# A change to a kernel

A Trainium2 kernel in Tile for eight cores. Each change is traced through the code before it is run; then its result is given, and at the end why.

## The inputs

From the reference program:

~~~python
D_MODEL = 1024
BATCH = 1
SEQ = 512
DEPTH = 1
DEC_BATCH = 1
DEC_SEQ = 512
PAST_LEN = 128
GRID_W = 64
QBLK = 128
D_PLE = 256
EPS = 1e-6
H_A = 4
DH_A = 64
W_A = H_A * 2 * DH_A
H_B = 8
KV_B = 2
REP_B = H_B // KV_B
DH_B = 64
W_B = H_B * DH_B
ROPE_THETA = 10000.0
H_C = 8
DH_C = 64
W_C = H_C * DH_C
NA_ROWS = 8
NA_COLS = 16
T5_BUCKETS = 32
T5_MAX_DIST = 128
IN_SIZES = (
    2 * H_A * DH_A, 2 * H_A * DH_A, W_A, W_A,
    W_B, KV_B * DH_B, KV_B * DH_B, W_B,
    W_C, W_C, W_C, W_C,
    3 * D_MODEL,
)
IN_W = sum(IN_SIZES)
kernel_name = "hybrid_diff_gqa_natten_encoder"
_drawn_inputs = setup_float32
def setup_float32(seed: int = 0) -> dict:
    key = jax.random.key(0)
    ks = jax.random.split(key, 20)
    f32 = jnp.float32
    def nrm(k, shape, scale):
        return jax.random.normal(k, shape, f32) * scale
    return {
        "x_prompt": nrm(ks[0], (BATCH, SEQ, D_MODEL), 1.0),
        "x_sample": nrm(ks[1], (DEC_BATCH, DEC_SEQ, D_MODEL), 1.0),
        "p_prompt": nrm(ks[2], (DEPTH, BATCH, SEQ, D_PLE), 1.0),
        "p_sample": nrm(ks[3], (DEPTH, DEC_BATCH, DEC_SEQ, D_PLE), 1.0),
        "t5_table": nrm(ks[4], (T5_BUCKETS, 2 * H_A), 0.2),
        "pre_norm_g": 1.0 + nrm(ks[5], (DEPTH, D_MODEL), 0.1),
        "w_in": nrm(ks[6], (DEPTH, D_MODEL, IN_W), D_MODEL ** -0.5),
        "lambda_qk": nrm(ks[7], (DEPTH, 4, DH_A), 0.1),
        "subln_g": 1.0 + nrm(ks[8], (DEPTH, 2 * DH_A), 0.1),
        "q_norm_g": 1.0 + nrm(ks[9], (DEPTH, DH_B), 0.1),
        "k_norm_g": 1.0 + nrm(ks[10], (DEPTH, DH_B), 0.1),
        "na_rpb": nrm(ks[11], (DEPTH, H_C, 2 * NA_ROWS - 1, 2 * NA_COLS - 1), 0.2),
        "w_branch_a": nrm(ks[12], (DEPTH, W_A, D_MODEL), W_A ** -0.5),
        "w_branch_b": nrm(ks[13], (DEPTH, W_B, D_MODEL), W_B ** -0.5),
        "w_branch_c": nrm(ks[14], (DEPTH, W_C, D_MODEL), W_C ** -0.5),
        "w_out": nrm(ks[15], (DEPTH, D_MODEL, D_MODEL), D_MODEL ** -0.5),
        "post_norm_g": 1.0 + nrm(ks[16], (DEPTH, D_MODEL), 0.1),
        "w_ple_proj": nrm(ks[17], (DEPTH, D_PLE, D_MODEL), D_PLE ** -0.5),
        "w_ple_gate": nrm(ks[18], (DEPTH, D_MODEL, D_MODEL), D_MODEL ** -0.5),
    }
def setup_float32(seed=0):
    import zlib
    import numpy as np
    out = dict(_drawn_inputs(seed))
    spreads = {}
    factors = {'q_norm_g': 8.0, 'k_norm_g': 8.0, 'na_rpb': 3.795}
    for name, (base, spread) in spreads.items():
        noise = np.random.default_rng([zlib.crc32(name.encode()), seed]).standard_normal(out[name].shape)
        drawn = base * np.exp(spread * noise) if base else spread * noise
        out[name] = __import__('jax').numpy.asarray(drawn.astype(out[name].dtype))
    for name, factor in factors.items():
        out[name] = (out[name] * factor).astype(out[name].dtype)
    return out
def setup_inputs():
    return {k: jnp.asarray(v).astype(jnp.bfloat16) for k, v in setup_float32(0).items()}
~~~

## The kernel

This version passes the check below. Parts that the changes do not touch are left out, as marked.

~~~python
import math
import contextlib
import numpy as np
import concourse.bass as bass
from concourse import mybir
from concourse.kernels.custom_comms.operand import DstId, remote_transfer
from concourse.libnrt import PhysicalAddress, get_dma_mask_from_physical, logical_to_physical_core_id
BF = mybir.dt.bfloat16
F32 = mybir.dt.float32
ACTF = mybir.ActivationFunctionType
ALU = mybir.AluOpType
AX = mybir.AxisListType
GROUPS = [list(range(8))]
ENGINES = {
    mybir.EngineType.SP, mybir.EngineType.Pool, mybir.EngineType.PE, mybir.EngineType.DVE, mybir.EngineType.Activation,
}
EPS = 1e-6
NEG = -1e30
def input_shard_spec():
    return {}
def _t5_onehot():
    rel = np.arange(-511, 512)
# ... lines 23 to 34 left out
def _rope():
    t = np.arange(512)
    row, col = (t // 64).astype(np.float32), (t % 64).astype(np.float32)
    inv = np.float32(10000.0) ** (-np.arange(16, dtype=np.float32) / np.float32(16))
    ang = np.stack([row[:, None] * inv, col[:, None] * inv], axis=1)
    ang = np.stack([ang, ang], axis=2)
    cos, sin = np.cos(ang), np.sin(ang).copy()
    sin[:, :, 0, :] *= -1.0
    return cos.reshape(512, 64), sin.reshape(512, 64)
LINES = 8
def _route_to_rank0(arm):
    rank = arm.logical % 8
    node = arm.node_id_4 & 1
    first = arm.logical - rank
    target = logical_to_physical_core_id(first, node, trn_type="TRN2")
    legal = get_dma_mask_from_physical(arm.pa.phys, target)
    use = [e for e in range(16) if legal >> e & 1][-LINES:]
    assert len(use) == LINES and target // 8 == arm.pa.phys // 8
    return rank, PhysicalAddress.from_phys(target), sum(1 << e for e in use)
def _np_bf16(a):
    return np.asarray(a).astype(mybir.dt.np(BF))
def kernel(tc, ins, outs):
# ... lines 57 to 75 left out
    scr_a = nc.dram_tensor("scr_a", [2, 1024], BF)
    scr_c = nc.dram_tensor("scr_c", [2, 576], BF)
# ... lines 78 to 83 left out
    ):
        warm = cp.tile([128, 1], F32, name="warm")
        nc.vector.memset(warm[:], 0.0)
        nc.scalar.activation(warm[:], warm[:], ACTF.Exp)
        ident = cp.tile([128, 128], BF, name="ident")
        nc.scalar.dma_start(out=ident[:], in_=ident_d[:, :])
        xt = cp.tile([128, 4, 1024], BF, name="xt", tag="s0")
        x_parts = [slice(0, 1), slice(1, 2), slice(2, 4)]
        x_loads = [[], []]
        for r in x_parts:
            for loads, src, cond in zip(x_loads, (xp, xs), (s == 0, s != 0)):
                loads.append(
                    nc.sync.dma_start(
                        out=xt[:, r, :],
# ... lines 98 to 102 left out
        def reads_x(ins, rb):
            for loads in x_loads:
                tc.add_manual_dep(
                    ins, loads[min(rb, 2)].name,
                    mybir.DependencyInfo(mybir.DependencyClass.Sync, mybir.DependencyReason.DATA),
                )
        t5t = cp.tile([32, 2], BF, name="t5t")
        oh = cp.tile([32, 1024], BF, name="oh", tag="thg")
        preg = cp.tile([128, 8], BF, name="preg")
        gq = cp.tile([128, 4, 64], BF, name="gq")
        rope = cp.tile([128, 2, 4, 64], F32, name="rope", tag="mT")
        cmask = cp.tile([128, 3, 32], BF, name="cmask")
        lam_in = cp.tile([128, 4, 64], BF, name="lam_in")
        sgc = cp.tile([128, 1], BF, name="sgc")
        fb = cp.tile([128, 2, 8, 32], BF, name="fb")
        fbm = cp.tile([128, 3, 2, 8, 32], BF, name="fbm")
        v = cp.tile([128, 4, 3, 66], BF, name="v")
        vC = cp.tile([128, 5, 2, 66], BF, name="vC")
        vT = cp.tile([128, 5, 8, 16], BF, name="vT")
        ckT = cp.tile([128, 8, 80], BF, name="ckT")
        identf = cp.tile([128, 128], F32, name="identf")
        nhalf = cp.tile([128, 16], F32, name="nhalf")
        preg32 = cp.tile([128, 8], F32, name="preg32")
        prow = cp.tile([8, 128], BF, name="prow", tag="x1T")
        tz = cp.tile([128, 2, 896], BF, name="tz")
        relb = cp.tile([2, 1024], BF, name="relb", tag="xon")
        tcols = [j * 128, 512 + j * 128, 3328 + j * 128, 3840 + j * 128, 1536 + j * 128, 2816 + j * 128, 4864 + j * 128, 4352 + j * 128]
        wTall = cp.tile([128, 8, 8, 128], BF, name="wTall", tag="s1")
        wT = [wTall[:, i] for i in range(8)]
        wV = cp.tile([128, 8, 384], BF, name="wV", tag="s2")
        xo = cp.tile([128, 1024], BF, name="xo")
        po = cp.tile([128, 256], BF, name="po")
        def wslice(col, n):
            return w_in[0, :, bass.ds(col, n)].rearrange("(k p) n -> p k n", p=128)
        def ldT(i):
            nc.sync.dma_start(out=wT[i], in_=wslice(tcols[i], 128))
        def rsqrt(out, in_, n):
            nc.gpsimd.tensor_tensor(out=out, in0=in_, in1=nhalf[:, 0:n], op=ALU.pow)
        ssq = cp.tile([128, 8], F32, name="ssq")
        rx = cp.tile([128, 8], F32, name="rx")
        hT = cp.tile([128, 8, 512], BF, name="hT", tag="s3")
        def row_factor(src, i, eng):
            junk = wk.tile([128, 1024], BF, name="junk")
            if eng:
                r = nc.scalar.activation(junk[:], src, ACTF.Square, accum_out=ssq[:, i:i + 1])
            else:
                r = nc.vector.tensor_tensor_reduce(
                    out=junk[:], in0=src, in1=src, scale=1.0, scalar=0.0, op0=ALU.mult, op1=ALU.add,
                    accum_out=ssq[:, i:i + 1],
                )
            if i < 4:
                reads_x(r.ins, i)
        def rsqrt_rows(a, b):
            nc.vector.tensor_scalar(
                out=ssq[:, a:b], in0=ssq[:, a:b], scalar1=1.0 / 1024, scalar2=EPS, op0=ALU.mult, op1=ALU.add
            )
            rsqrt(rx[:, a:b], ssq[:, a:b], b - a)
        flip = [0]
        def evac(out, in_):
            flip[0] ^= 1
            if flip[0]:
                nc.scalar.copy(out=out, in_=in_)
            else:
                nc.vector.tensor_copy(out=out, in_=in_)
        def x_half(rb, kg):
            tp = ps.tile([128, 4, 128], BF, name="tp0", tag=["tp", "S", "o", "pj"][rb], bufs=2)
            for k in range(4):
                t = nc.tensor.transpose(tp[:, k, :], xt[:, rb, (kg * 4 + k) * 128:(kg * 4 + k + 1) * 128], ident[:])
                reads_x(t.ins, rb)
            return tp
        def x_out(rb, kg, tp, act):
            rows = slice(rb * 128, (rb + 1) * 128)
            if act:
                for k in range(4 * kg, 4 * kg + 4):
                    nc.scalar.activation(hT[:, k, rows], tp[:, k - 4 * kg, :], ACTF.Copy, scale=preg32[:, k:k + 1])
            else:
                nc.vector.tensor_tensor(
                    out=hT[:, kg * 4:kg * 4 + 4, rows], in0=tp[:],
                    in1=preg[:, kg * 4:kg * 4 + 4].unsqueeze(2).to_broadcast([128, 4, 128]), op=ALU.mult,
                )
        RB = cp.tile([128, 512], F32, name="RB", tag="x1T")
        bqk = cp.tile([128, 4, 192], F32, name="bqk", tag="x1")
        bk, bq = bqk[:, :, 0:64], bqk[:, :, 64:192]
        def token_proj(rb, part):
            p = ps.tile([128, 512], F32, name="pj", bufs=2)
# ... lines 188 to 200 left out
        def projT(i):
            p = ps.tile([128, 512], F32, name="pj", bufs=2)
            for k in range(8):
                nc.tensor.matmul(p[:], lhsT=wT[i][:, k, :], rhs=hT[:, k, :], start=(k == 0), stop=(k == 7))
            return p
        def proj_halves(i, then):
            p = ps.tile([128, 512], F32, name="pj", bufs=2)
            for k in range(8):
                nc.tensor.matmul(p[:], lhsT=wT[i][:, k, :], rhs=hT[:, k, :], start=(k == 0), stop=(k == 7))
                if k == 3:
                    yield
            then(p)
            yield
        def evac_qk(p, scale, name, rev=0):
            t = cp.tile([128, 512], BF, name=name)
            o, a, r = t[:], p[:], RB[:]
            if rev:
                o, a, r = (z.rearrange("p (a b) -> p a b", b=rev) for z in (o, a, r))
                o = o[:, :, ::-1]
            nc.vector.scalar_tensor_tensor(out=o, in0=a, scalar=scale, in1=r, op0=ALU.mult, op1=ALU.mult)
            return t
        def evac_cq(p):
            t = cp.tile([128, 512], BF, name="cqT")
            o = t[:].rearrange("p (q r i) -> p r q i", q=4, r=8)[:, ::-1, :, ::-1]
            a, r = (z[:].rearrange("p (r q i) -> p r q i", q=4, r=8) for z in (p, RB))
            for qb in range(4):
                nc.vector.scalar_tensor_tensor(
                    out=o[:, :, qb], in0=a[:, :, qb], scalar=0.125, in1=r[:, :, qb], op0=ALU.mult, op1=ALU.mult
                )
            return t
        def evac_ck(p):
            a, r = (z[:].rearrange("p (r c) -> p r c", r=8) for z in (p, RB))
            nc.vector.tensor_tensor(out=ckT[:, :, 8:72], in0=a, in1=r, op=ALU.mult)
            return ckT
        def evac_cv(p):
            a, r = (z[:].rearrange("p (r c) -> p r c", r=8) for z in (p, RB))
            for g in range(5):
                m = slice(8 if g == 0 else 0, 8 if g == 4 else 16)
                c = slice(16 * g - 8 + m.start, 16 * g - 8 + m.stop)
                nc.vector.tensor_tensor(out=vT[:, g, :, m], in0=a[:, :, c], in1=r[:, :, c], op=ALU.mult)
        def cv_turn():
            tp = ps.tile([128, 5, 128], BF, name="tp", bufs=2)
            for g in range(5):
                nc.tensor.transpose(tp[:, g, :], vT[:, g].rearrange("p r m -> p (r m)"), ident[:])
            nc.vector.tensor_copy(out=vC[:, :, :, 0:64], in_=tp[:].rearrange("p g (h d) -> p g h d", h=2))
        ysend = [cp.tile([128, 512], BF, name=f"ysend{b}") for b in range(3)]
        yrecv = [cp.tile([128, 8, 64], BF, name=f"yrecv{b}") for b in range(3)]
        gT = [None] * 3
        def gate(b, p):
            gx = wk.tile([128, 512], BF, name="gx")
            nc.vector.tensor_tensor(out=gx[:], in0=p[:], in1=RB[:], op=ALU.mult)
            th = wk.tile([128, 512], BF, name="th")
            nc.scalar.activation(th[:], gx[:], ACTF.Tanh, scale=0.5)
            g = cp.tile([128, 512], BF, name=f"gT{b}")
            nc.vector.scalar_tensor_tensor(out=g[:], in0=th[:], scalar=1.0, in1=gx[:], op0=ALU.add, op1=ALU.mult)
            if b == 0:
                nc.vector.tensor_scalar(out=g[:], in0=g[:], scalar1=sg4[:], scalar2=None, op0=ALU.mult)
            gT[b] = g
        with tc.manual_schedule(engines=ENGINES):
            zeros = wk.tile([128, 512], BF, name="junk2")
            nc.vector.memset(zeros[:], 0.0)
            def keep_busy(n):
                idle = ps.tile([128, 512], F32, name="idle", tag="o", bufs=2)
                for _ in range(n):
                    nc.tensor.matmul(idle[:], lhsT=zeros[:, 0:128], rhs=zeros[:], start=True, stop=True)
# ... lines 266 to 295 left out
            tp = ps.tile([128, 8], BF, name="tp0", tag="pj", bufs=2)
# ... lines 297 to 316 left out
            tabq = cp.tile([128, 2, 4, 64], F32, name="tabq", tag="wpe")
            tabk = cp.tile([128, 2, 4, 64], F32, name="tabk")
# ... lines 319 to 326 left out
            sqk = cp.tile([128, 4, 3], F32, name="sqk")
            rqk = cp.tile([128, 4, 3], F32, name="rqk")
            sq = cp.tile([128, 4, 192], F32, name="sq", tag="pe")
            k32 = cp.tile([128, 4, 64], F32, name="k32", tag="rpk")
            k2 = cp.tile([128, 4, 64], F32, name="k2", tag="rp2")
            q32 = cp.tile([128, 4, 2, 64], F32, name="q32", tag="wg5")
            q2 = cp.tile([128, 4, 2, 64], F32, name="q2", tag="wg4")
            kn = cp.tile([128, 4, 2, 64], BF, name="kn")
            qn = cp.tile([128, 4, 2, 2, 64], BF, name="qn", tag="yo0")
            def halves_of(ap, heads):
                return ap.rearrange("p (g h f) -> p g h f", h=2, f=16) if heads == 1 else ap.rearrange(
                    "p e (g h f) -> p e g h f", h=2, f=16
                )
            def swap_k(rb):
                xv, tv, sv = (halves_of(z, 1) for z in (bk[:, rb], k2[:, rb], tabk[:, 1, rb]))
                for hh in range(2):
                    nc.gpsimd.tensor_tensor(out=tv[:, :, hh, :], in0=xv[:, :, 1 - hh, :], in1=sv[:, :, hh, :], op=ALU.mult)
            def swap_q(rb):
                xv, tv = (halves_of(z, 2) for z in (bq[:, rb].rearrange("p (e d) -> p e d", e=2), q2[:, rb]))
                sv = halves_of(tabq[:, 1, rb], 1)
                for hh in range(2):
                    nc.vector.tensor_tensor(
                        out=tv[:, :, :, hh, :], in0=xv[:, :, :, 1 - hh, :],
                        in1=sv[:, :, hh, :].unsqueeze(1).to_broadcast([128, 2, 2, 16]), op=ALU.mult,
                    )
# ... lines 352 to 377 left out
            rps = ps.tile([128, 512], F32, name="o", tag="o", bufs=2)
# ... lines 379 to 384 left out
            relp = [ps.tile([2, 512], F32, name="S", bufs=2) for _ in range(2)]
# ... lines 386 to 393 left out
            pk = []
            akT_steps = proj_halves(1, pk.append)
            next(akT_steps)
            def tok2T(src, name, act=True):
                tp = ps.tile([128, 4, 128], BF, name="tp", bufs=2)
                for rb in range(4):
                    nc.tensor.transpose(tp[:, rb, :], src(rb), ident[:])
                t = cp.tile([128, 512], BF, name=name)
                if act:
                    nc.scalar.copy(out=t[:], in_=tp[:].rearrange("p a d -> p (a d)"))
                else:
                    nc.vector.tensor_copy(out=t[:], in_=tp[:].rearrange("p a d -> p (a d)"))
                return t
# ... lines 407 to 412 left out
        wg = [cp.tile([128, 8, 512], BF, name=f"wg{c}", tag="s0" if c == 0 else f"wg{c}") for c in range(6)]
        wb = cp.tile([128, 12, 1024], BF, name="wb")
        with tc.manual_schedule(engines={mybir.EngineType.SP, mybir.EngineType.Pool}):
# ... lines 416 to 433 left out
            def load(out, in_):
                big.append(nc.sync.dma_start(out=out, in_=in_).ins)
                if len(big) > 2:
                    tc.add_manual_dep(
                        big[-1], big[-3].name,
                        mybir.DependencyInfo(mybir.DependencyClass.Sync, mybir.DependencyReason.DATA),
                    )
# ... lines 441 to 447 left out
            lprod = cp.tile([128, 2, 64], F32, name="lprod")
            lamv = lam_in[:].rearrange("p (a b) d -> p a b d", a=2)
            nc.gpsimd.tensor_tensor(out=lprod[:], in0=lamv[:, :, 0, :], in1=lamv[:, :, 1, :], op=ALU.mult)
            lsum = cp.tile([128, 2], F32, name="lsum")
            nc.vector.reduce_sum(out=lsum[:], in_=lprod[:], axis=AX.X)
            lexp = cp.tile([128, 2], F32, name="lexp")
            nc.scalar.activation(lexp[:], lsum[:], ACTF.Exp)
            nlam = cp.tile([128, 1], F32, name="nlam")
# ... lines 456 to 458 left out
            sg4 = cp.tile([128, 1], F32, name="sg4")
            nc.vector.tensor_scalar(out=sg4[:], in0=sgc[:], scalar1=0.4, scalar2=None, op0=ALU.mult)
            at = {}
            def softmax(S, bias_ap, total=None, scale=1.0, window=False):
                nmx = wk.tile([128, 1], F32, name="nmx", bufs=6)
                P = wk.tile([128, 512], BF, name="P", bufs=6)
                if window:
                    t = wk.tile([128, 512], F32, name="t", tag="t", bufs=3)
# ... lines 467 to 474 left out
                elif bias_ap is not None:
                    t = wk.tile([128, 512], F32, name="t", tag="t", bufs=3)
# ... lines 477 to 486 left out
            def transposed(P, tag="tp", n=4):
                tp = ps.tile([128, 4, 128], BF, name="tp", tag=tag, bufs=2)
                for kb in range(n):
                    at["turn"] = nc.tensor.transpose(tp[:, kb, :], P[:, kb * 128:(kb + 1) * 128], ident[:])
                PT = wk.tile([128, 4, 128], BF, name="PT", bufs=3)
                at["PT"] = nc.vector.tensor_copy(out=PT[:, 0:n, :], in_=tp[:, 0:n, :])
                return PT
            def pv(PT, v, n, chunks=4):
                o = ps.tile([128, 512], F32, name="o", bufs=2)
                for kb in range(chunks):
                    at["pv"] = nc.tensor.matmul(
                        o[:, 0:n], lhsT=PT[:, kb, :], rhs=v(kb), start=(kb == 0), stop=(kb == chunks - 1)
                    )
                return o
            def finish(b, qb, yn):
                def rows(ap):
                    if b == 2:
                        return ap.rearrange("p (r q i) -> p r q i", q=4, r=8)[:, ::-1, qb, ::-1]
                    ap = ap[:, qb * 128:(qb + 1) * 128]
                    return ap if b == 1 else ap[:, ::-1]
                tp = ps.tile([128, 4, 128], BF, name="tp", bufs=2)
# ... lines 508 to 512 left out
                )
            def exchange(cc, b):
                inc = cc.remote_dma_broadcast_einops(
                    yrecv[b][:], ysend[b][:], remote_sem=cc.sems[b], rearrange="R p (S r) -> S p R r", sizes={"r": 64}
                )
                cc.wait_inc(cc.sems[b], inc, acquire=[yrecv[b][:]])
            class TileA:
                def __init__(self, qb, m):
                    self.qb, self.m = qb, m
                def scores(self):
                    m, qb = self.m, self.qb
                    S = ps.tile([128, 512], F32, name="S", bufs=2)
                    i = nc.tensor.matmul(
                        S[:], lhsT=aqT[m * 64:(m + 1) * 64, qb * 128:(qb + 1) * 128], rhs=akT[m * 64:(m + 1) * 64, :],
                        start=True, stop=True,
                    )
                    off = 384 - 128 * qb
                    self.l = wk.tile([128, 1], F32, name="rl", bufs=6)
                    self.P = softmax(S, tz[:, m, off:off + 512], self.l[:])
                    heads_a[qb, m] = self
                    return i
                def turn(self):
                    if self.m == 0:
                        return
                    first = heads_a[self.qb, 0]
                    c = wk.tile([128, 1], F32, name="c")
                    nc.vector.reciprocal(out=c[:], in_=self.l[:])
                    nc.vector.scalar_tensor_tensor(
                        out=c[:], in0=c[:], scalar=first.l[:], in1=nlam[:], op0=ALU.mult, op1=ALU.mult
                    )
                    both = wk.tile([128, 512], BF, name="both")
                    nc.vector.scalar_tensor_tensor(
                        out=both[:], in0=self.P[:], scalar=c[:], in1=first.P[:], op0=ALU.mult, op1=ALU.add
                    )
                    self.PT = transposed(both)
                def values(self):
                    if self.m == 0:
                        return
                    o = pv(self.PT, lambda kb: v[:, kb, 0:2, 0:64], 128)
                    rl = wk.tile([128, 1], F32, name="rl", bufs=6)
                    nc.vector.reciprocal(out=rl[:], in_=heads_a[self.qb, 0].l[:])
                    y = wk.tile([128, 128], F32, name="y")
                    nc.scalar.activation(y[:], o[:, 0:128], ACTF.Copy, scale=rl[:])
                    ss = wk.tile([128, 1], F32, name="ss")
                    junk = wk.tile([128, 128], F32, name="junk2")
                    nc.vector.tensor_tensor_reduce(
                        out=junk[:], in0=y[:], in1=y[:], scale=1.0, scalar=0.0, op0=ALU.mult, op1=ALU.add,
                        accum_out=ss[:],
                    )
                    nc.vector.tensor_scalar(
                        out=ss[:], in0=ss[:], scalar1=1.0 / 128, scalar2=EPS, op0=ALU.mult, op1=ALU.add
                    )
                    r = wk.tile([128, 1], F32, name="r")
                    rsqrt(r[:], ss[:], 1)
                    yn = wk.tile([128, 128], BF, name="yn")
                    nc.vector.tensor_scalar(out=yn[:], in0=y[:], scalar1=r[:], scalar2=None, op0=ALU.mult)
                    return lambda: finish(0, self.qb, yn)
            class TileBC:
                def __init__(self, b, qb, h, qk, vv, bias):
                    self.a = (b, qb, h, qk, vv, bias)
                def scores(self):
                    b, qb, h, qk, vv, bias = self.a
                    S = ps.tile([128, 512], F32, name="S", bufs=2)
                    ql, kr = qk(h)
                    if b == 2:
                        kr = kr[:, :, 16 * qb:16 * qb + 32]
                    i = nc.tensor.matmul(
                        S[:, 0:256] if b == 2 else S[:], lhsT=ql[:, qb * 128:(qb + 1) * 128], rhs=kr, start=True, stop=True
                    )
                    self.P = softmax(S, bias(h, qb), window=b == 2, scale=rqk[:, qb, 1 + h:2 + h] if b == 1 else 1.0)
                    return i
                def turn(self, last=False):
                    self.PT = transposed(self.P, "S" if last else "tp", 2 if self.a[0] == 2 else 4)
                def values(self):
                    b, qb, h, qk, vv, bias = self.a
                    o = pv(self.PT, lambda kb: vv(h, kb, qb), 65, 2 if b == 2 else 4)
                    if h == 0:
                        heads_bc[b, qb] = wk.tile([128, 128], BF, name="yn")
                    yn = heads_bc[b, qb]
                    rl = wk.tile([128, 1], F32, name="rl", bufs=6)
                    at["rl"] = nc.vector.reciprocal(out=rl[:], in_=o[:, 64:65])
                    nc.scalar.activation(yn[:, h * 64:(h + 1) * 64], o[:, 0:64], ACTF.Copy, scale=rl[:])
                    if h == 1:
                        return lambda: finish(b, qb, yn)
            heads_a, heads_bc, late = {}, {}, {}
            tiles = [
                TileBC(1, qb, h, lambda h: (bqT[h][:], bkT[:]), lambda h, kb, qb: v[:, kb, 2, 0:65], lambda h, qb: None)
                for qb in range(4) for h in range(2)
            ]
            tiles += [TileA(qb, m) for qb in range(4) for m in range(2)]
            tiles += [
                TileBC(
                    2, qb, h, lambda h: (late["cqT"][h * 64:(h + 1) * 64, :], ckT[h * 64:(h + 1) * 64]),
                    lambda h, kb, qb: vC[:, qb + kb, h, 0:65],
                    lambda h, qb: fbm[:, (qb + 1) // 2 if qb < 3 else 2, h].rearrange("p r m -> p (r m)"),
                )
                for qb in range(4) for h in range(2)
            ]
            thg = cp.tile([128, 6, 512], BF, name="thg")
            hTo = cp.tile([128, 8, 128], BF, name="hTo")
            pT = cp.tile([128, 2, 128], BF, name="pT")
            xon = cp.tile([128, 1024], BF, name="xon", tag="xon")
            def mask_windows(n):
                nc.gpsimd.tensor_tensor(
                    out=fbm[:, n].rearrange("p h r m -> p (h r) m"), in0=fb[:].rearrange("p h r m -> p (h r) m"),
                    in1=cmask[:, n, :].unsqueeze(1).to_broadcast([128, 16, 32]), op=ALU.add,
                )
            def own_norm():
                row_factor(xo[:], 4, True)
                rsqrt_rows(4, 5)
                nc.scalar.activation(xon[:], xo[:], ACTF.Copy, scale=rx[:, 4:5])
            def own_rows():
                for kg in range(2):
                    tp = ps.tile([128, 4, 128], BF, name="tp", bufs=2)
                    for k in range(4):
                        nc.tensor.transpose(tp[:, k, :], xon[:, (kg * 4 + k) * 128:(kg * 4 + k + 1) * 128], ident[:])
                    nc.vector.tensor_tensor(
                        out=hTo[:, kg * 4:kg * 4 + 4, :], in0=tp[:],
                        in1=preg[:, kg * 4:kg * 4 + 4].unsqueeze(2).to_broadcast([128, 4, 128]), op=ALU.mult,
                    )
                tp = ps.tile([128, 4, 128], BF, name="tp", bufs=2)
                for k in range(2):
                    nc.tensor.transpose(tp[:, k, :], po[:, k * 128:(k + 1) * 128], ident[:])
                nc.vector.tensor_scalar(out=pT[:], in0=tp[:, 0:2, :], scalar1=0.5, scalar2=None, op0=ALU.mult)
            def own_gate(c):
                p = ps.tile([128, 4, 128], F32, name="pj", bufs=2)
                for i in range(4):
                    for k in range(8):
                        nc.tensor.matmul(
                            p[:, i, :], lhsT=wg[c][:, k, i * 128:(i + 1) * 128], rhs=hTo[:, k, :],
                            start=(k == 0), stop=(k == 7),
                        )
                    if i == 1:
                        yield
                with tc.issue_after(at["exp"].ins) if c == 0 else contextlib.nullcontext():
                    nc.scalar.activation(thg[:, c, :], p[:].rearrange("p a r -> p (a r)"), ACTF.Tanh, scale=0.5)
                yield
            def last_loads():
                late["wpe"] = wpe = cp.tile([128, 2, 1024], BF, name="wpe")
                load(wpe[:], ins["w_ple_proj"][0, :, :].rearrange("(k p) n -> p k n", p=128))
                late["wo"] = wo = cp.tile([128, 8, 1024], BF, name="wo", tag="s1")
                for i in range(2):
                    load(
                        wo[:, 4 * i:4 * i + 4, :],
                        ins["w_out"][0, i * 512:(i + 1) * 512, :].rearrange("(k p) n -> p k n", p=128),
                    )
                late["pgb"] = pgb = cp.tile([128, 1024], BF, name="pgb", tag="rp2")
                load(pgb[:], ins["post_norm_g"][0, :].partition_broadcast(128))
            def load_wpg(i):
                mark = wk.tile([1, 1], F32, name="mark")
                m = nc.gpsimd.memset(mark[:], 0.0).ins
                late["wpg", i] = cp.tile([128, 4, 1024], BF, name=f"wpg{i}", tag=f"s{2 + i}")
                load(
                    late["wpg", i][:],
                    ins["w_ple_gate"][0, i * 512:(i + 1) * 512, :].rearrange("(k p) n -> p k n", p=128),
                )
                tc.add_manual_dep(
                    big[-1], m.name, mybir.DependencyInfo(mybir.DependencyClass.Sync, mybir.DependencyReason.DATA)
                )
            prs = {}
            def branch_steps(b, c):
                late["p", b, c] = p = ps.tile([128, 512], F32, name="pj", bufs=2)
                for i in range(4):
                    for k in range(4):
                        at["branch"] = nc.tensor.matmul(
                            p[:, i * 128:(i + 1) * 128],
                            lhsT=wb[:, 4 * b + k, c * 512 + i * 128:c * 512 + (i + 1) * 128],
                            rhs=yrecv[b][:, 2 * k:2 * k + 2, :].rearrange("p a r -> p (a r)"),
                            start=(k == 0), stop=(k == 3),
                        )
                    if i % 2:
                        yield
            def branch_mm(b, c):
                for _ in branch_steps(b, c):
                    pass
                return late["p", b, c]
            def branch_out(b, c, p, behind=None):
                prs[b, c] = pr = wk.tile([128, 512], BF, name="pr", bufs=6)
                with tc.issue_after(behind.ins) if behind else contextlib.nullcontext():
                    nc.vector.scalar_tensor_tensor(
                        out=pr[:], in0=thg[:, 2 * b + c, :], scalar=1.0, in1=p[:], op0=ALU.add, op1=ALU.mult
                    )
            def branch(b, c):
                branch_out(b, c, branch_mm(b, c))
            def branch_sum(c):
                prs["s", c] = a2 = wk.tile([128, 512], BF, name="a2")
                nc.vector.tensor_tensor(out=a2[:], in0=prs[0, c][:], in1=prs[1, c][:], op=ALU.add)
            def once(*fs):
                for f in fs:
                    f()
                yield
            def put(name, f):
                return lambda p: late.__setitem__(name, f(p))
            gates = [proj_halves(4 + b, lambda p, b=b: gate(b, p)) for b in range(3)]
            av = [once(lambda rb=rb: token_proj(rb, 1)) for rb in range(4)]
            fill = [[av[0]]]
            cq = proj_halves(2, put("cqT", evac_cq))
            ck = proj_halves(3, evac_ck)
            cv = proj_halves(7, evac_cv)
            own = [own_gate(c) for c in range(6)]
            fill += [[cq, av[1]], [once(own_norm), cq], [ck, av[2]], [ck, av[3]], [once(own_rows), gates[0]], [gates[0]]]
            fill += [[gates[2]], [gates[2], once(last_loads)], [cv], [cv]]
            fill[5].append(once(lambda: mask_windows(0)))
            fill[6].append(once(lambda: mask_windows(1)))
            fill[7].append(once(lambda: mask_windows(2)))
            for c in (1, 2, 3, 4, 5, 0):
                fill += [[own[c]], [own[c]]]
            fill[12].append(once(cv_turn))
            fill += [[], [], []]
            with tc.collective(replica_groups=GROUPS, shared_outs=[y[:] for y in yrecv], sems=3) as cc:
                ahead = [tiles[0].scores(), tiles[1].scores()]
                with tc.issue_after(ahead[1].ins):
                    next(akT_steps)
                akT = evac_qk(pk[0], 1.0, "akT")
                for _ in gates[1]:
                    pass
                tiles[0].turn()
                done = {}
                def complete(i):
                    if done.get(i):
                        done[i]()
                    for last, b in ((15, 1), (15, 0), (23, 2)):
                        if i == last:
                            exchange(cc, b)
                            if b != 1:
                                load_wpg(b // 2)
                def step(i):
                    if i % 2 == 0 and i + 2 < len(tiles):
                        for t in tiles[i + 2:i + 4]:
                            ahead.append(t.scores())
                    if i + 1 < len(tiles):
                        tiles[i + 1].turn(**({"last": True} if i >= 21 else {}))
                    complete(i - 1)
                    done[i] = tiles[i].values()
                for i in range(23):
                    step(i)
                    for g in fill[i]:
                        with tc.issue_after(ahead[min(i + 2, 23)].ins):
                            next(g)
                b0 = branch_steps(1, 0)
                with tc.issue_after(at["turn"].ins):
                    next(b0)
                with tc.issue_after(at["branch"].ins):
                    step(23)
                with tc.issue_after(at["pv"].ins):
                    next(b0)
                with tc.issue_after(at["branch"].ins):
                    done[23]()
                branch_out(1, 0, late["p", 1, 0], at["ysend"])
                with tc.issue_after(at["yT"].ins):
                    p = branch_mm(1, 1)
                branch_out(1, 1, p, at["ysend"])
                exchange(cc, 2)
                load_wpg(1)
            for c in range(2):
                branch(0, c)
                branch_sum(c)
            wo, pgb, wpe = (late[n] for n in ("wo", "pgb", "wpe"))
            wpg = [late["wpg", i] for i in range(2)]
            every = [cp.tile([128, 2, 8, 256], BF, name=f"every{c}", tag=f"wg{c + 1}") for c in range(2)]
            with tc.collective(replica_groups=GROUPS, shared_outs=[e[:] for e in every], sems=4, stream="out") as cc:
                mT = cp.tile([128, 8, 128], BF, name="mT")
                zg = cp.tile([128, 1024], BF, name="zg", tag="x1")
                x1T = cp.tile([128, 8, 128], BF, name="x1T", tag="x1T")
                halves = [slice(0, 512), slice(512, 1024)]
                for c in range(2):
                    branch(2, c)
                    nc.vector.tensor_tensor(
                        out=mT[:, 4 * c:4 * c + 4, :].rearrange("p a r -> p (a r)"), in0=prs["s", c][:], in1=prs[2, c][:],
                        op=ALU.add,
                    )
                zp = [ps.tile([128, 512], F32, name="S", bufs=2) for _ in range(2)]
                for kg in range(2):
                    for c in range(2):
                        for k in range(4 * kg, 4 * kg + 4):
                            z_at = nc.tensor.matmul(
                                zp[c][:], lhsT=mT[:, k, :], rhs=wo[:, k, halves[c]], start=(k == 0), stop=(k == 7)
                            )
                zs = cp.tile([128, 2], F32, name="zs")
                zt = cp.tile([128, 1], F32, name="zt")
                for c in range(2):
                    junk = wk.tile([128, 512], BF, name="junk3", tag="junk")
                    nc.scalar.activation(junk[:], zp[c][:], ACTF.Square, accum_out=zs[:, c:c + 1])
                    if c == 0:
                        zt_at = nc.vector.tensor_scalar(
                            out=zs[:, 0:1], in0=zs[:, 0:1], scalar1=1.0 / 1024, scalar2=4 * EPS, op0=ALU.mult, op1=ALU.add
                        )
                    else:
                        zt_at = nc.vector.scalar_tensor_tensor(
                            out=zt[:], in0=zs[:, 1:2], scalar=1.0 / 1024, in1=zs[:, 0:1], op0=ALU.mult, op1=ALU.add
                        )
                    with tc.issue_after(zt_at.ins):
                        nc.vector.tensor_tensor(out=zg[:, halves[c]], in0=zp[c][:], in1=pgb[:, halves[c]], op=ALU.mult)
                zr = cp.tile([128, 1], F32, name="zr")
                rsqrt(zr[:], zt[:], 1)
                zdiag = cp.tile([128, 128], BF, name="zdiag")
                nc.vector.tensor_scalar(out=zdiag[:], in0=ident[:], scalar1=zr[:], scalar2=None, op0=ALU.mult)
                tps = [ps.tile([128, 4, 128], F32, name="x1p", tag="tp", bufs=2) for _ in range(2)]
                pe = cp.tile([128, 1024], BF, name="pe", tag="xon")
                with tc.issue_after(z_at.ins):
                    pp = [ps.tile([128, 512], F32, name="pp", tag="pj", bufs=2) for _ in range(2)]
                    for c in range(2):
                        for k in range(2):
                            nc.tensor.matmul(
                                pp[c][:], lhsT=pT[:, k, :], rhs=wpe[:, k, halves[c]], start=(k == 0), stop=(k == 1)
                            )
                    for src, rhs, first in ((xo, ident, True), (zg, zdiag, False)):
                        for c in range(2):
                            for k in range(4):
                                nc.tensor.matmul(
                                    tps[c][:, k, :], lhsT=src[:, (c * 4 + k) * 128:(c * 4 + k + 1) * 128], rhs=rhs[:],
                                    start=(first and k == 0), stop=(k == 3 and not first),
                                )
                for c in range(2):
                    nc.scalar.copy(out=pe[:, halves[c]], in_=pp[c][:])
                nc.scalar.copy(out=x1T[:, 0:4, :], in_=tps[0][:])
                nc.vector.tensor_copy(out=x1T[:, 4:8, :], in_=tps[1][:])
                bp = [ps.tile([128, 512], F32, name="bp", tag="pj" if i < 2 else "o", bufs=2) for i in range(4)]
                for i in range(4):
                    for k in range(8):
                        nc.tensor.matmul(
                            bp[i][:, 0:256], lhsT=x1T[:, k, :], rhs=wpg[k // 4][:, k % 4, i * 256:(i + 1) * 256],
                            start=(k == 0), stop=(k == 7),
                        )
                x1pe = cp.tile([128, 1024], BF, name="x1pe", tag="wg5")
                yo = cp.tile([128, 1024], BF, name="yo", tag="yo0")
                ths = []
                def out_gate(i):
                    ths.append(wk.tile([128, 256], BF, name="gth", tag="th"))
                    nc.scalar.activation(ths[i][:], bp[i][:, 0:256], ACTF.Tanh, scale=0.5)
                def out_row(i):
                    sl = slice(i * 256, (i + 1) * 256)
                    nc.vector.scalar_tensor_tensor(
                        out=x1pe[:, sl], in0=zg[:, sl], scalar=zr[:], in1=xo[:, sl], op0=ALU.mult, op1=ALU.add
                    )
                    nc.vector.tensor_tensor(out=x1pe[:, sl], in0=x1pe[:, sl], in1=pe[:, sl], op=ALU.add)
                def out_sum(i):
                    sl = slice(i * 256, (i + 1) * 256)
                    u = wk.tile([128, 256], BF, name="gu", tag="a2")
                    nc.vector.tensor_tensor(out=u[:], in0=ths[i][:], in1=pe[:, sl], op=ALU.mult)
                    nc.vector.tensor_tensor(out=yo[:, sl], in0=u[:], in1=x1pe[:, sl], op=ALU.add)
                for i in range(4):
                    out_row(i)
                for i in range(4):
                    out_gate(i)
                    out_sum(i)
                for si in range(2):
                    nc.scalar.dma_start(
                        out=outs[si][0, 0:64, :], in_=yo[si * 64:(si + 1) * 64, :], cond=(pid == 0),
                    )
                for arm in tc.SwitchCoreId([mybir.EngineType.Pool], n=256):
                    rank, at, mask = _route_to_rank0(arm)
                    if rank == 0:
                        cc.wait_entry_barrier(synchronizes=[e[:] for e in every])
                    for i in range(4):
                        if rank == 0:
                            cc.wait_inc(cc.sems[i], 7 * LINES, acquire=[every[i // 2][:, i % 2]])
                        else:
                            cc.remote_dma_fused([
                                remote_transfer(
                                    dst_ids=[DstId(rid=at.rid, pnc=at.pnc)], dma_engine_mask=mask,
                                    remote_sem=cc.sems[i].sem, src=yo[:, i * 256:(i + 1) * 256], dst=every[i // 2][:, i % 2, rank, :],
                                )
                            ])
                for i in range(4):
                    c, q = divmod(i, 2)
                    sl = slice(i * 256, (i + 1) * 256)
                    for si in range(2):
                        nc.sync.dma_start(
                            out=outs[si][0, 64:512, sl].rearrange("(r p) d -> p r d", p=64),
                            in_=every[c][si * 64:(si + 1) * 64, q, 1:8, :], cond=(pid == 0),
                        )
~~~

## The check

Each version is built for the chip and then run in the instruction-level simulator with its race detector on. The run must end, and the outputs must be finite and agree with the reference within bounds. A version can fail by a data race, a semaphore race, a deadlock, NaN or inf, wrong values, a read of memory that it has not written, or a refusal by the build. The simulator fills memory that was never written with NaN and refuses most reads of bytes that still belong to an earlier tile. Tile gives a tile its slot at its first write; tiles of one tag take their slots in the order in which the code first writes them, while other ready work may be reordered; a deadlock over slots is found when the kernel is built.

## Change 1, to the kernel above

~~~diff
--- before.py
+++ after.py
@@ -710,14 +710,13 @@
             ck = proj_halves(3, evac_ck)
             cv = proj_halves(7, evac_cv)
             own = [own_gate(c) for c in range(6)]
-            fill += [[cq, av[1]], [once(own_norm), cq], [ck, av[2]], [ck, av[3]], [once(own_rows), gates[0]], [gates[0]]]
-            fill += [[gates[2]], [gates[2], once(last_loads)], [cv], [cv]]
+            fill += [[cq, av[1]], [once(own_norm), cq], [ck, av[2]], [ck, av[3]], [once(own_rows), cv], [cv, gates[0]]]
+            fill += [[once(cv_turn), gates[0]], [gates[2]], [gates[2], once(last_loads)]]
             fill[5].append(once(lambda: mask_windows(0)))
             fill[6].append(once(lambda: mask_windows(1)))
             fill[7].append(once(lambda: mask_windows(2)))
             for c in (1, 2, 3, 4, 5, 0):
                 fill += [[own[c]], [own[c]]]
-            fill[12].append(once(cv_turn))
             fill += [[], [], []]
             with tc.collective(replica_groups=GROUPS, shared_outs=[y[:] for y in yrecv], sems=3) as cc:
                 ahead = [tiles[0].scores(), tiles[1].scores()]
~~~

### Trace

1. Hunk by hunk.
 - First changed line: entries 5 and 6 of `fill` become `[once(own_rows), cv]` and `[cv, gates[0]]`. They touch PSUM tag `pj`, `vT`, `wT[7]`, `hT` and `RB`.
 - Second: entries 7 to 9 become `[once(cv_turn), gates[0]]`, `[gates[2]]` and `[gates[2], once(last_loads)]`. They touch tags `tp`, `pj`, `s1`, `wpe`, `rp2`, and `vC`, `gT0`, `gT2`.
 - Removed: `fill[12].append(once(cv_turn))`. The own-gate entries move up by one.

2. Does the list still fit the loop? After: index 0 is `av[0]`, 1 to 6 the first addition, 7 to 9 the second, 10 to 21 the twelve own entries, 22 to 24 empty. The length is 25, and `for i in range(23)` reads 0 to 22. The old list had 26 entries, with own at 11 to 22. No index error arises, and the mask appends at 5, 6 and 7 still hit existing lists.

3. Are the generators advanced the right number of times? `proj_halves` yields at `k == 3` and after `then(p)`, so it needs two `next` calls. `cv` gets 5 and 6, `gates[0]` 6 and 7, `gates[2]` 8 and 9. `own[1]` gets 10 and 11, `own[0]` 20 and 21. Each `once` gets one. No StopIteration, and no half left unrun.

4. Is `vT` complete before `cv_turn`? Trip 5 runs k 0 to 3 of `wT[7]`; trip 6 runs k 4 to 7 and then `evac_cv`, which writes `vT[:, g, :, m]`. Trip 7 transposes `vT[:, g]`. So the producer precedes the reader in code, and Tile derives the wait. For g=0 the columns m 0:8, and for g=4 the columns 8:16, are not written by `evac_cv`; their fill is not in printed lines. The move keeps both calls far after the left-out setup in code order, so that fill is not bypassed by this hunk.

5. Can `pj`, with two slots, cycle? Trip 3 opens ck and then `token_proj(2)`; trip 4 ends ck before `token_proj(3)`. Trip 5: `own_rows` claims `tp` only, then cv claims a `pj`. Trip 6: cv's second half and `evac_cv` come before `gates[0]` claims the next `pj`. Trip 7: `cv_turn` claims `tp`, then gate 0 ends. At most one generator of this group is open at any claim. Every wait of a claim therefore points backwards in code.

6. Does `cv_turn`'s `tp` fit and stay ordered? It holds 5*128*2 = 1280 bytes, inside a 2 KiB bank, which the Trainium skill's PSUM page gives as the limit for one matmul output. At trip 7 the neighbours are the `finish` from `complete(6)`, if any, and then in step 8 `turn(9)`'s `transposed`. The DVE copy to `vC` directly follows the transposes, so its release needs no later instruction. `issue_after(ahead[9])` names a score already traced in step 6, as `step(6)` appended tiles 8 and 9. No forward edge.

7. Is anything now read too late or too early? `finish(0, ...)` first runs from `done[9]` in `complete(9)`, step 10; `gT[0]` is set at trip 7. `finish(2, ...)` first comes from tile 17 at step 18; `gT[2]` is set at trip 9. `vC` is first read by tile 16's `values` at step 16; it is written at trip 7 and never overwritten afterwards in printed lines. `gate(0)` reads `sg4`, written before the tiles.

8. Does `last_loads` break slot `s1`? `wo` takes the slot of `wTall`. Its readers now are cv (trips 5, 6), gates 0 (6, 7) and gates 2 (8, 9); at trip 9 `gates[2]` precedes `once(last_loads)` in the list. All readers come before the claim. Previously cv read after the call, so this is a tighter order. `big` still receives these loads before `load_wpg(0)` at step 16; `hT` in `s3` is replaced only by `load_wpg(1)` at the end.

9. Does the earlier `own[0]` tanh have its anchor? Its second half at trip 21 uses `at["exp"]`, set in left-out softmax lines. The last scores, tiles 22 and 23, are traced in step 20, so at 21 the name is the same as it was at 22. `own` reads `hTo`, written by `own_rows` at trip 5, and `wg[c]`, whose loads were traced earlier; `thg` is still filled before `branch_out`.

10. Could the earlier cv lack `wT[7]`? Its `ldT` call is left out. It could only delay TensorE, provided it is traced before the tiles; all other loads traced there precede them.

11. Weighing: no fault found. The riskiest new access is `cv_turn` reading `vT` one trip after `evac_cv`, closed by `[cv, gates[0]]` standing before `[once(cv_turn), gates[0]]`. The forecast is a pass, with a small remainder for unseen setup.

Verdict before the run: it passes the check (chance of passing: 93 in 100).

### Result

The version passed the check.

## Why change 1 passed

A near version produced NaN or inf:

~~~text
concourse.bass_interp.WorkerFailure: Worker process crashed during simulation: 1 (exit code 1), 2 (exit code 1), 3 (exit code 1), 4 (exit code 1), 5 (exit code 1), 6 (exit code 1), 7 (exit code 1), 8 (exit code 1)
Worker 1 raised bass_rust.NonfiniteError: tp_1064 has 65536 nan elements, 80%
(The other workers' errors are in this exception's `raised`, and on stderr.)
~~~

From that version to this one:

~~~diff
--- before.py
+++ after.py
@@ -711,6 +711,6 @@
             cv = proj_halves(7, evac_cv)
             own = [own_gate(c) for c in range(6)]
-            fill += [[cq, av[1]], [once(own_norm), cq], [ck, av[2]], [ck, av[3]], [once(own_rows), gates[0]], [gates[0]]]
-            fill += [[gates[2]], [gates[2], once(last_loads)]]
+            fill += [[cq, av[1]], [once(own_norm), cq], [ck, av[2]], [ck, av[3]], [once(own_rows), cv], [cv, gates[0]]]
+            fill += [[once(cv_turn), gates[0]], [gates[2]], [gates[2], once(last_loads)]]
             fill[5].append(once(lambda: mask_windows(0)))
             fill[6].append(once(lambda: mask_windows(1)))
@@ -718,7 +718,4 @@
             for c in (1, 2, 3, 4, 5, 0):
                 fill += [[own[c]], [own[c]]]
-                if c == 2:
-                    fill += [[cv], [cv]]
-            fill[13].append(once(cv_turn))
             fill += [[], [], []]
             with tc.collective(replica_groups=GROUPS, shared_outs=[y[:] for y in yrecv], sems=3) as cc:
~~~

The rule comes from the code: `cv_turn` transposes every `vT[:, g]`, so it must be traced after the `next(cv)` that runs `evac_cv`. That is the second call, because `proj_halves` yields at `k == 3` before `then(p)`. Here `cv` stands at entries 5 and 6 and `once(cv_turn)` at entry 7, one trip after `evac_cv` writes `vT`.

In the near version the fixed entries end at 8, `own[1]` takes 9 and 10, `own[2]` 11 and 12, and `[cv], [cv]` take 13 and 14. `fill[13].append(once(cv_turn))` then puts the transposes after the first half of `cv` and before the trip that calls `evac_cv`. Tile orders accesses as the code traces them, so nothing makes these reads wait for a later write.

The message fits. `tp` in `cv_turn` has 128 * 5 * 128 = 81920 elements. `evac_cv` writes 8 + 16 + 16 + 16 + 8 = 64 of the 80 columns `(g, m)`, and 64/80 of 81920 is 65536, the reported 80%. The finite 20% matches the pads, `0:8` of g=0 and `8:16` of g=4, which must be filled in lines not printed. Placing `cv_turn` in the list itself, after `[cv, gates[0]]`, removes the dependence on a hand-counted index. The passing kernel before the change had `cv` at 9 and 10 and `fill[12]`.

On a chip. No chip run of this version is shown, and a pass in the simulator leaves that open.

The trace in hindsight. The forecast was right. Step 4 decided it: `evac_cv` at trip 6, `cv_turn` at trip 7. Step 11 also named this as the riskiest access, which is the one the near version breaks.

Step 8 is false in "Its readers now are cv (trips 5, 6), gates 0 (6, 7) and gates 2 (8, 9)". `wTall` is also read by `cq` at trips 1 and 2, `ck` at 3 and 4, and by `akT_steps` and `gates[1]` before the loop. All come before `last_loads` at trip 9, so its conclusion stands.

Steps 4, 9 and 10 lean on left-out lines: the `vT` pads, `at["exp"]` and `ldT(7)`. The pass shows no fault from any of them; the near message's 20% finite share supports filled pads.

To carry over. When entries of a list of generator steps are moved and another step is attached by a numeric index, recount the index and check that the reader lands after the producer's last `next`, the one that runs its evacuation, not merely after its first.
